# A change to a kernel

A Trainium2 kernel in Tile. Each change is traced through the code before it is run; then its result is given, and at the end why.

## The inputs

From the reference program:

~~~python
D_MODEL = 1024
BATCH = 1
SEQ = 256
DEPTH = 2
CHUNK = 64
N_A_LAYERS = max(1, DEPTH // 2)
N_B_LAYERS = DEPTH - N_A_LAYERS
GLA_HEADS = 4
GLA_DK = D_MODEL // 2 // GLA_HEADS
GLA_DV = D_MODEL // GLA_HEADS
GLA_GATE_RANK = 16
GLA_GATE_TAU = 16.0
GLA_HK = GLA_HEADS * GLA_DK
GLA_HV = GLA_HEADS * GLA_DV
GLA_IN = 2 * GLA_HK + 2 * GLA_HV + GLA_GATE_RANK
DIFF_HEADS = 8
DIFF_DH = D_MODEL // (2 * DIFF_HEADS)
DIFF_DV = 2 * DIFF_DH
DIFF_QK = DIFF_HEADS * DIFF_DH
Q_BLOCK = 128
REL_BUCKETS = 32
REL_MAX_DIST = 128
MOE_GROUPS = 4
MOE_EXPERTS_PER_GROUP = 4
MOE_EXPERTS = MOE_GROUPS * MOE_EXPERTS_PER_GROUP
MOE_TOPK = 2
MOE_FF = D_MODEL // 2
DEEPNORM_ALPHA = (2.0 * DEPTH) ** 0.25
DEEPNORM_BETA = (8.0 * DEPTH) ** -0.25
LN_EPS = 1e-5
NEG_INF = -1e30
D_CONV = 256
CONV_GROUPS = 4
CONV_WIDTH = 3
D_GMLP = 256
GMLP_HEADS = 4
GMLP_HEAD_DIM = D_GMLP // GMLP_HEADS
GMLP_CHUNK = 128
HEAD_DIM = 64
NSA_HEADS = 8
NSA_KV_HEADS = 2
NSA_GROUP = NSA_HEADS // NSA_KV_HEADS
def setup_inputs(seed=0):
    out = dict(first_inputs(seed))
    for name, value in second_inputs(seed + 1).items():
        if name != "x":
            out[name + "_2"] = value
    return out
def setup_inputs(seed=0):
    import zlib
    import numpy as np
    out = dict(_drawn_inputs(seed))
    spreads = {}
    factors = {'b_lam_k1': 8.0, 'b_lam_q2': 8.0, 'b_g_sub': 3.939, 'ck_b1_2': 2.935}
    for name, (base, spread) in spreads.items():
        noise = np.random.default_rng([zlib.crc32(name.encode()), seed]).standard_normal(out[name].shape)
        drawn = base * np.exp(spread * noise) if base else spread * noise
        out[name] = jnp.asarray(drawn.astype(out[name].dtype))
    for name, factor in factors.items():
        out[name] = (out[name] * factor).astype(out[name].dtype)
    return out
~~~

## The kernel

This version passes the check below. Parts that the changes do not touch are left out, as marked.

~~~python
import math
from contextlib import ExitStack
import concourse.bass as bass
import concourse.tile as tile
from concourse import mybir
from concourse.masks import make_identity
from concourse._compat import with_exitstack
F32 = mybir.dt.float32
F32R = mybir.dt.float32r
BF16 = mybir.dt.bfloat16
I32 = mybir.dt.int32
AF = mybir.ActivationFunctionType
# ... lines 13 to 16 left out
P = 128
T = 256
D = 1024
NK = D // P
# ... lines 21 to 37 left out
def block_kernel(ctx: ExitStack, tc: tile.TileContext, A: dict, out: bass.AP, stop=None, cap=CAP):
    nc = tc.nc
    V, S, G, PE = nc.vector, nc.scalar, nc.gpsimd, nc.tensor
    def pool(stack, **kw):
        return stack.enter_context(tc.tile_pool(**kw))
    def phase_pool(stack, name, bufs=1):
        return pool(stack, name=name, bufs=bufs, reuse_waits="tile")
    const = pool(ctx, name="const", bufs=1)
    stream = pool(ctx, name="stream", bufs=1)
    base = pool(ctx, name="base", bufs=1)
    tiny = pool(ctx, name="tiny", bufs=2)
    psum = pool(ctx, name="psum", bufs=2, space=PSUM)
    dram = pool(ctx, name="dram", bufs=1, space=DRAM)
    uid = [0]
    def nm(s):
        uid[0] += 1
        return f"{s}_{uid[0]}"
    def ps(tag):
        return psum.tile([P, 512], F32, tag=tag, name=nm(tag), bufs=4 if tag == "acc" else 2)
    next_unit = [0]
    behind = []
    def unit(sub=V):
# ... lines 60 to 63 left out
        else:
            r = stream.tile([P, UNIT], F32, tag="raw", name=f"raw{u}", bufs=RAW)
            nc.sync.dma_start(r, A["wts"][u])
        hi = stream.tile([P, UNIT], F32R, tag="hi", name=f"hi{u}", bufs=HL)
        lo = stream.tile([P, UNIT], F32R, tag="lo", name=f"lo{u}", bufs=HL)
        for c in range(2):
            s = slice(c * UNIT // 2, (c + 1) * UNIT // 2)
            for ins in split(hi[:, s], lo[:, s], r[:, s], sub):
                queue_behind(ins)
        return hi, lo
    def queue_behind(ins):
        for b in behind:
            if b.ins.engine == ins.ins.engine:
                tc.add_manual_dep(ins.ins, b.ins.name,
                                  mybir.DependencyInfo(mybir.DependencyClass.NoSync, mybir.DependencyReason.DATA),
                                  reason="issue order")
    def mm3(o, lh, ll, rh, rl, start, stop):
        PE.matmul(o, lh, rh, start=start, stop=False)
        PE.matmul(o, lh, rl, start=False, stop=False)
        return PE.matmul(o, ll, rh, start=False, stop=stop)
    def split(hi, lo, src, sub=V):
        return [S.copy(hi, src), sub.tensor_tensor(lo, src, hi, op=ALU.subtract)]
    def row_bcast(eng, dst, src, offset, n):
        eng.dma_start(dst, bass.AP(tensor=src.tensor, offset=src.offset + offset, ap=[[0, dst.shape[0]], [1, n]]))
    x32 = base.tile([P, NK, T], F32, tag="x32", name="x32_0")
    first = stream.tile([P, UNIT], F32, tag="raw", name="raw0", bufs=RAW)
    for q in range(2):
        nc.sync.dma_start(x32[:, q * 4:q * 4 + 4, :], A["xT"][:, q * 4:q * 4 + 4, :])
        nc.sync.dma_start(first[:, q * 1024:q * 1024 + 1024], A["wts"][0][:, q * 1024:q * 1024 + 1024])
    ident = const.tile([P, P], F32, name="ident")
    make_identity(nc, ident)
    io = const.tile([P, P], F32, name="io")
    G.iota(io, pattern=[[1, P]], base=1, channel_multiplier=0, allow_small_or_imprecise_dtypes=True)
# ... lines 97 to 104 left out
    V.tensor_scalar(upper, jp, 0.0, None, op0=ALU.is_gt)
# ... lines 106 to 108 left out
    V.tensor_scalar(lower64, jp, 0.0, None, op0=ALU.is_lt)
# ... lines 110 to 115 left out
    V.tensor_scalar(mask_ge, jp, 0.0, None, op0=ALU.is_ge)
# ... lines 117 to 124 left out
    V.tensor_scalar(cmp_neg, cmp_end, 0.0, NEG, op0=ALU.is_gt, op1=ALU.mult)
    cmp_01 = const.tile([P, 2, 15], F32, name="cmp_01")
    V.tensor_scalar(cmp_01, cmp_end, 0.0, None, op0=ALU.is_le)
    halves_of = const.tile([P, 2, 31], F32, name="halves_of")
    for i in range(2):
        V.tensor_tensor(halves_of[:, i, :], ident[:, i * 64:i * 64 + 31], ident[:, i * 64 + 32:i * 64 + 63], op=ALU.add)
    base_e = const.tile([P, 4], F32, name="base_e")
    G.memset(base_e, math.e)
    def load_router(layer):
        rw = const.tile([P, NK, 20], F32, tag="route_w", name=nm("route_w"))
        rb = const.tile([P, 20], F32, tag="route_b", name=nm("route_b"))
        tc.keep_in_program_order(S.dma_start(rw, A["route_w"][layer]))
        row_bcast(S, rb, A["route_b"], layer * 20, 20)
        return rw, rb
    def rsqrt(dst, var, n):
        t = tiny.tile([P, 4], F32, tag="rs", name=nm("rs"), bufs=4)
        V.tensor_scalar(t[:, :n], var, EPS, None, op0=ALU.add)
        G.tensor_tensor(dst, t[:, :n], mhalf[:, :n], op=ALU.pow)
    def neg_scores(out, neg_max, p, bias):
        V.tensor_tensor_reduce(out, p, bias, scale=-1.0, scalar=3e38, op0=ALU.add, op1=ALU.min, accum_out=neg_max)
    ax = base.tile([P, 2, D], F32, name="ax")
    def new_pair():
        return (base.tile([P, NK, T], F32R, tag="xh", name=nm("xh")),
                base.tile([P, NK, T], F32R, tag="xl", name=nm("xl")))
    ln_idx = [0]
    def load_gb():
        i = ln_idx[0]
        ln_idx[0] += 1
        gb = base.tile([P, 2, D], F32, tag="gb", name=nm("gb"))
# ... lines 154 to 160 stand in the diff
            if tb:
                with tc.issue_after(self.last.ins):
                    return self._high(tb)
            return self._high(tb)
        def _high(self, tb):
            with tc.high_priority(200):
                return self._rows(tb)
        def _rows(self, tb):
            r, accs = ax[:, tb, :], self.accs[tb]
            halves = [slice(h * 512, (h + 1) * 512) for h in range(2)]
            sums = tiny.tile([P, 2], F32, tag="lns", name=nm("lns"))
            sq = tiny.tile([P, 1], F32, tag="lnq", name=nm("lnq"))
            mean = tiny.tile([P, 1], F32, tag="lnm", name=nm("lnm"))
# ... lines 174 to 182 stand in the diff
            with first:
                for h, sl in enumerate(halves):
                    V.scalar_tensor_tensor(accs[h], r[:, sl], mean, self.gb[:, 0, sl], op0=ALU.add, op1=ALU.mult)
            V.tensor_scalar(var, sq, 1.0 / D, EPS, op0=ALU.mult, op1=ALU.add)
            self.alone = [square, G.tensor_tensor(rs, var, mhalf[:, :1], op=ALU.pow)]
            with second:
                for h, sl in enumerate(halves):
                    self.last = V.scalar_tensor_tensor(r[:, sl], accs[h], rs, self.gb[:, 1, sl],
                                                       op0=ALU.mult, op1=ALU.add)
            return r
        def transposed(self, tb, r, put):
            for q in range(2):
                pt = ps("acc")
                for i in range(4):
                    k = q * 4 + i
                    PE.transpose(pt[:, i * P:(i + 1) * P], r[:, k * P:(k + 1) * P], ident)
                last = put((slice(None), slice(q * 4, q * 4 + 4), slice(tb * P, tb * P + P)),
                    pt.rearrange("p (a b) -> p a b", a=4))
            return last
    def ln_to_T(ln):
        pair = new_pair()
        def step(tb, second=None):
            r = ln.rows(tb)
            if second:
                behind[:] = ln.alone[1:]
                second()
            with tc.high_priority(200):
                behind[:] = ln.transposed(tb, r, lambda sl, p: split(pair[0][sl], pair[1][sl], p))
# ... lines 211 to 217 left out
    def mm_B(o, x, u, cb):
        wh, wl = u
        for k in range(NK):
            s = slice(k * 256 + cb * P, k * 256 + cb * P + P)
            mm3(o[:, :T], wh[:, s], wl[:, s], x[0][:, k, :], x[1][:, k, :], k == 0, k == NK - 1)
    def mm_A(o, x, u, tb, half=None, late=False):
        wh, wl = u
        ts_ = slice(tb * P, tb * P + P)
        n = 256 if half is None else 512
        blocks = [(kk, kk + (4 * half if half else 0)) for kk in range(UNIT // n)]
# ... lines 228 to 230 left out
        for i, ((kk, k), (part, w)) in enumerate(terms):
            last = PE.matmul(o[:, :n], x[part][:, k, ts_], w[:, kk * n:kk * n + n],
                             start=i == 0 and blocks[0][1] == 0,
                             stop=i == len(terms) - 1 and blocks[-1][1] == NK - 1)
        return last
    def out_proj(y, us, tb, accs, first=0, start=True, stop=True):
        ts_ = slice(tb * P, tb * P + P)
        for n, (wh, wl) in enumerate(us):
            order = [(kb, h, p) for kb in range(2) for h in range(2) for p in ((0, wh), (0, wl), (1, wh))]
            if n == 0:
                order.sort(key=lambda o: o[2][0])
            if n == len(us) - 1:
                order.sort(key=lambda o: o[1])
            for i, (kb, h, (part, w)) in enumerate(order):
                k = first + n * 2 + kb
                s = slice(kb * 1024 + h * 512, kb * 1024 + h * 512 + 512)
                PE.matmul(accs[h], y[part][:, k, ts_], w[:, s],
                          start=start and n == 0 and not any(o[1] == h for o in order[:i]),
                          stop=stop and n == len(us) - 1 and not any(o[1] == h for o in order[i + 1:]))
    def rows_to_T(r, y, tb, k0, nk, tags):
        for q in range(0, nk, 4):
            n = min(4, nk - q)
            pt = ps(tags[(q // 4) % len(tags)])
            for i in range(n):
                PE.transpose(pt[:, i * P:(i + 1) * P], r[:, (q + i) * P:(q + i + 1) * P], ident)
            sl = (slice(None), slice(k0 + q, k0 + q + n), slice(tb * P, tb * P + P))
            last = split(y[0][sl], y[1][sl], pt[:, :n * P].rearrange("p (a b) -> p a b", a=n))
        return last
    def gla():
        with ExitStack() as st:
# ... lines 261 to 263 left out
            for q in range(4):
                sl = (slice(None), slice(q * 2, q * 2 + 2), slice(None))
                split(x[0][sl], x[1][sl], x32[sl])
            wlr = c.tile([P, NK, 16], F32, name="wlr")
            S.dma_start(wlr, A["gla_lr"])
            wg2 = c.tile([33, 512], F32, name="wg2")
            V.memset(wg2, 0.0)
            S.dma_start(wg2[0:16, :], A["a_w_gate2"][0])
            S.dma_start(wg2[32:33, :], A["a_b_gate"])
# ... lines 273 to 275 left out
            pk = [ps("acc"), ps("acc")]
            for half in range(2):
                for tb in range(2):
                    mm_A(pk[tb], x, us[half], tb, half)
            pl = ps("ma")
            for k in range(NK):
                PE.matmul(pl[:16, :T], wlr[:, k, :], x32[:, k, :], start=k == 0, stop=k == NK - 1)
            S.copy(lrT[0:16, :], pl[:16, :T])
            v = [c.tile([P, D], F32, tag=f"v{tb}", name=f"v{tb}") for tb in range(2)]
            def values(h):
                us = [unit(), unit()]
                po = [ps("ma"), ps("mb")]
                for half in range(2):
                    for tb in range(2):
                        mm_A(po[tb], x, us[half], tb, half)
# ... lines 291 to 294 left out
            y = c.tile([P, 2, D], F32, name="y")
            zs = y[:, 0, :].rearrange("p (a b) -> p a b", a=2)
            t = y[:, 1, :].rearrange("p (a b) -> p a b", a=2)
            for tb in range(2):
                z = ps("acc")
# ... lines 300 to 303 left out
            S.activation(t, t, AF.Exp, scale=-1.0)
# ... lines 305 to 307 left out
            for tb in range(2):
                after = ps("acc")
                PE.matmul(after, lower64, la[:, tb, :], start=True, stop=True)
                S.activation(kd[:, tb, :], after, AF.Exp, scale=1.0 / 16.0)
                V.tensor_tensor(kd[:, tb, :], pk[tb], kd[:, tb, :], op=ALU.mult)
            dec = c.tile([P, 4, 4], F32, name="dec")
            pd = ps("acc")
# ... lines 315 to 318 left out
            S.activation(dec.rearrange("p a b -> p (a b)"), pd[:, :16], AF.Exp, scale=1.0 / 16.0)
# ... lines 320 to 322 left out
            for i in range(2):
                u = unit()
                for cb in range(2):
                    o = ps(("ma", "mb")[cb])
# ... lines 327 to 329 left out
            tc.keep_in_program_order(S.dma_start(ax, A["x"].rearrange("o (t p) d -> p (o t) d", p=P)))
# ... lines 331 to 334 left out
            gb = load_gb()
            sg = c.tile([P, 2, D], F32, name="sg")
# ... lines 337 to 339 left out
            def norm(tb):
                ss = tiny.tile([P, 4], F32, tag="ss", name=nm("ss"))
                rs = tiny.tile([P, 4], F32, tag="rs4", name=nm("rs4"))
                for h in range(4):
                    sl = slice((h % 2) * 256, (h % 2) * 256 + 256)
                    S.activation(y[:, tb, h * 256:(h + 1) * 256], po[tb][h // 2][:, sl], AF.Square, scale=1.0 / 16.0,
                                 accum_out=ss[:, h:h + 1])
                rsqrt(rs, ss, 4)
                V.tensor_tensor(sg[:, tb, :], sg[:, tb, :], gn, op=ALU.mult)
                for h in range(4):
                    sl = slice((h % 2) * 256, (h % 2) * 256 + 256)
# ... lines 351 to 354 left out
            def new_keys(tb):
                for hp in range(2):
                    pkv = [ps(("ma", "mb")[hp]) for _ in range(2)]
                    added[tb, hp] = pkv
                    for i in range(2):
                        h = hp * 2 + i
                        for half in range(2):
                            pt = slice(half * 64, half * 64 + 64)
                            last = PE.matmul(pkv[half][:, i * 256:(i + 1) * 256], kd[pt, tb, h * P:(h + 1) * P],
                                             v[tb][pt, h * 256:(h + 1) * 256], start=True, stop=True)
                return last
            def gate(ch, hf):
                tb, half = divmod(ch, 2)
                if hf == 0:
                    gates[ch] = ps("acc")
                last = mm_A(gates[ch], x, ur[half * 2 + hf], tb, hf)
                if hf == 1:
                    S.activation(sg[:, tb, half * 512:(half + 1) * 512], gates[ch], AF.Silu)
                return last
            def read(ch):
                tb, half = divmod(ch, 2)
                pt = slice(half * 64, half * 64 + 64)
                if half == 0:
                    po[tb] = [ps("acc"), ps("acc")]
                cur = w.tile([P, 4, 256], F32, tag="state", name=nm("state"))
                for hp in range(2):
                    pkv = added[tb, hp][half]
                    if ch == 0:
                        V.tensor_copy(cur[:, hp * 2:hp * 2 + 2, :].rearrange("p a b -> p (a b)"), pkv)
                    else:
                        for i in range(2):
                            h = hp * 2 + i
                            V.scalar_tensor_tensor(cur[:, h, :], state[0][:, h, :], dec[:, h, ch:ch + 1],
                                                   pkv[:, i * 256:(i + 1) * 256], op0=ALU.mult, op1=ALU.add)
                for h in range(4):
                    last = PE.matmul(po[tb][h // 2][pt, (h % 2) * 256:(h % 2) * 256 + 256],
                                     qT[:, h, ch * 64:(ch + 1) * 64], cur[:, h, :], start=True, stop=True)
                state[0] = cur
                return last
            gates, yTs = {}, []
            def turn(tb):
                yT = [c.tile([P, NK, P], F32R, tag=t, name=nm("yT")) for t in (f"v{tb}", ("la", "kd")[tb])]
                yTs.append(yT)
                behind[:] = rows_to_T(y[:, tb, :], yT, 0, 0, NK, ("ma", "mb"))
# ... lines 399 to 402 left out
            last = None
            for piece, *args in pieces:
                with (tc.issue_after(last.ins) if last else ExitStack()):
                    ins = piece(*args)
                last = ins or last
            us += [unit(), unit()]
            accs = []
            for tb in range(2):
                if tb:
                    turn(1)
                accs.append([ps("acc"), ps("acc")])
                out_proj(yTs[tb], us, 0, accs[tb])
            return LN(gb, accs), scratch, router
    def moe(layer, ln, wr, rb):
        XX = new_pair()
        xT = base.tile([P, NK, T], F32, tag="x32", name=nm("x32"))
        Xr = [[t[:, tb * 4:(tb + 1) * 4, :].rearrange("p a b -> p (a b)") for tb in range(2)] for t in XX]
        with ExitStack() as st:
            c = phase_pool(st, f"moe{layer}")
            w = phase_pool(st, f"moew{layer}", 2)
            sel_iota = io
            if cap != P:
                sel_iota = c.tile([P, P], F32, name="sel_iota")
                V.tensor_copy(sel_iota, io)
                V.memset(sel_iota[:, cap:], -1.0)
            oh = c.tile([P, 2, 4], F32, name="oh")
            posp = c.tile([P, 2, 4], F32, name="posp")
# ... lines 430 to 432 left out
            cnti = c.tile([P, 1], I32, name="cnti")
            def first_max(eq, val, mx):
                m = tiny.tile([P, 1], F32, tag="fm", name=nm("fm"))
                V.tensor_scalar(eq, val, mx, None, op0=ALU.is_equal)
                V.tensor_tensor(eq, eq, rev, op=ALU.mult)
                V.reduce_max(m, eq, axis=AX)
                return V.tensor_scalar(eq, eq, m, None, op0=ALU.is_equal)
            routed, chosen = {}, []
            def logits(tb):
                pl = ps("ma")
                for k in range(NK):
                    PE.matmul(pl[:, :20], xT[:, k, tb * P:(tb + 1) * P], wr[:, k, :], start=k == 0, stop=k == NK - 1)
                return pl
            def route(tb, pl):
                lg = c.tile([P, 20], F32, name=nm("lg"))
                V.tensor_tensor(lg, pl[:, :20], rb, op=ALU.add)
# ... lines 449 to 451 left out
                pp = ps("ma")
                for t in range(tb + 1):
                    PE.matmul(pp[:, 0:4], upper if t == tb else ones, oh[:, t, :], start=t == 0, stop=t == tb)
                V.scalar_tensor_tensor(posp[:, tb, :], pp[:, 0:4], 1.0, oh[:, tb, :], op0=ALU.add, op1=ALU.mult)
                routed[tb] = (lg, gmax)
            def slots(tb, g):
                return V.tensor_scalar(Pm[:, tb, g, :], sel_iota, posp[:, tb, g:g + 1], None, op0=ALU.is_equal)
            def weigh(tb):
# ... lines 460 to 481 left out
                V.scalar_tensor_tensor(pr2, oh1, -2.0, pr, op0=ALU.mult, op1=ALU.add)
                V.reduce_max(m2, pr2, axis=AX)
                first_max(oh2, pr2, m2)
                V.tensor_tensor(oh1, oh1, oh2, op=ALU.add)
                V.tensor_tensor(m1, m1, m2, op=ALU.add)
# ... lines 487 to 492 left out
            def group_weights(Pg, g, tag, bank="acc"):
                p = ps(bank)
                for tb in range(2):
                    PE.matmul(p[:, 0:4], Pg(tb).bitcast(F32), comb[:, tb, g, :], start=tb == 0, stop=tb == 1)
                cs = w.tile([P, 4], F32, tag="cs" + tag, name=nm("cs"))
                V.tensor_copy(cs, p[:, 0:4])
                return cs
            def group_PT(Pg, tag, bank="acc"):
                p = ps(bank)
                for tb in range(2):
                    PE.transpose(p[:, tb * P:(tb + 1) * P], Pg(tb).bitcast(F32), ident)
                PT = w.tile([P, T], F32R, tag="PT" + tag, name=nm("PT"))
                S.copy(PT, p[:, :T])
                return PT
            def gather(Pg, rows, banks=("acc", "acc")):
                p = [ps(banks[h]) for h in range(2)]
                for h in range(2):
                    sl = slice(h * 512, (h + 1) * 512)
                    for tb in range(2):
                        for i in range(2):
                            PE.matmul(p[h], Pg(tb), Xr[i][tb][:, sl], start=tb + i == 0, stop=tb + i == 2)
                    (S.copy if h == 0 else V.tensor_copy)(rows[:, sl], p[h])
            def gathered_T(rows, put, banks=("acc", "acc")):
                for h in range(2):
                    pt = ps(banks[h])
                    for j in range(4):
# ... lines 519 to 542 stand in the diff
                        sl = slice(h * 512, (h + 1) * 512)
                        V.tensor_tensor(ax[:, tb, sl], ax[:, tb, sl], res[tb][h], op=ALU.add)
            def hidden_T(h):
                p = ps("acc")
                for i in range(4):
                    PE.transpose(p[:, i * P:(i + 1) * P], h[:, i * P:(i + 1) * P], ident)
                return hidden_parts(p)
            def hidden_parts(p):
                hh = w.tile([P, 4, P], F32R, tag="hh", name=nm("hh"))
                hl = w.tile([P, 4, P], F32R, tag="hl", name=nm("hl"))
# ... lines 553 to 562 stand in the diff
                        order.sort(key=lambda o: o[1])
                    for fb, half in order:
                        f = n * 2 + fb
                        s = slice(fb * 1024 + half * 512, fb * 1024 + half * 512 + 512)
                        mm3(ycur[0][half], hh[:, f, :], hl[:, f, :], dh[:, s], dl[:, s],
                            e % 4 == 0 and f == 0, e % 4 == 3 and f == 3)
                if e % 4 == 3 and PT is not None:
                    add(scatter(PT, *y_parts(ycur[0], *y_tile())))
            middle = []
            def GU(xg, tag, us=None):
                o = ps(tag)
                for half in range(2):
                    wh, wl = us[half] if us else unit()
                    terms = [(kk, p) for kk in range(4) for p in ((0, wh), (0, wl), (1, wh))]
                    if us:
                        terms.sort(key=lambda t: t[1][0])
                    for i, (kk, (part, weights)) in enumerate(terms):
                        last = PE.matmul(o, xg[part][:, half * 4 + kk, :], weights[:, kk * 512:kk * 512 + 512],
                                  start=half == 0 and i == 0, stop=half == 1 and i == len(terms) - 1)
                    middle[half:] = [last]
                return o
            def prepare(g):
                Pg = lambda tb: Pm[:, tb, g, :]
                if g:
                    for tb in range(2):
                        slots(tb, g)
                rows = base.tile([P, D], F32, tag="x32", name=nm("xrow"))
                gather(Pg, rows)
                return rows, Pg
            gathered = []
            def prepared(rows, Pg):
                res = [w.tile([P, NK, P], F32R, tag=f"xg{i}", name=nm("xg")) for i in range(2)]
                def put(ks, p):
                    gathered[:] = split(res[0][:, ks, :], res[1][:, ks, :], p)
                gathered_T(rows, put)
                return res, Pg
            u0 = [unit(G)]
            lgs = []
            def parts(tb, sub, *ahead):
                behind[:] = ahead
                for ins in split(Xr[0][tb], Xr[1][tb], ax[:, tb, :], sub):
                    queue_behind(ins)
            for tb in range(2):
                with tc.high_priority(200):
                    r = ln.rows(tb)
                    if tb:
                        parts(0, G, *ln.alone)
                    act = ln.transposed(tb, r, lambda sl, p: S.copy(xT[sl], p))
                    if tb:
                        with tc.issue_after(ln.last.ins):
                            route(0, lgs[0])
                            slots(0, 0)
                        behind[:] = chosen
                        u0.append(unit())
                    lgs.append(logits(tb))
            parts(1, G, act)
            with tc.high_priority(200):
                route(1, lgs[1])
                slot = slots(1, 0)
            behind[:] = [act, slot]
# ... lines 623 to 628 stand in the diff
                if e % 4 == 0:
                    xg, Pg = nxt
                pg_ = GU(xg, "ma", None if e else u0)
                with tc.issue_after(middle[0].ins):
                    if e == 0:
                        for tb in range(2):
                            weigh(tb)
                            queue_behind(S.mul(ax[:, tb, :], ax[:, tb, :], ALPHA))
                        pc = ps("acc")
                        for tb in range(2):
                            PE.matmul(pc[:, 0:4], ones, oh[:, tb, :], start=tb == 0, stop=tb == 1)
                        V.reduce_max(cnt, pc[:, 0:4], axis=AX)
                        V.tensor_copy(cnti, cnt)
                    if e % 4 == 0:
                        cs = group_weights(Pg, g, "")
                        PT = group_PT(Pg, "")
                if pend:
                    hT = hidden_T(pend[1])
                sgt = w.tile([P, 512], F32, tag="sg", name=nm("sg"))
                S.activation(sgt, pg_, AF.Silu)
                if e % 4 == 3 and g < 3:
                    nxt = prepare(g + 1)
                pu_ = GU(xg, "mb")
                h = w.tile([P, 512], F32, tag="h", name=nm("h"))
# ... lines 653 to 710 stand in the diff
        c = base.tile([32, 2048], F32, tag="gb", name="relb")
        tab, oneh, rows = c[:, 0:8], c[:, 512:896], c[0:8, 1024:1408]
        tc.keep_in_program_order(S.dma_start(tab, A["rel_table"]))
        S.dma_start(oneh, A["buckets"])
        p = ps("acc")
        PE.matmul(p[0:8, :384], tab, oneh, start=True, stop=True)
        S.copy(rows, p[0:8, :384])
        S.dma_start(once, rows)
        S.dma_start(scratch, bass.AP(tensor=once.tensor, offset=once.offset, ap=[[0, P], [384, 8], [1, 384]]))
        return scratch
    def diff(scratch, ln):
        x, ln_step = ln_to_T(ln)
        with ExitStack() as st:
            c = phase_pool(st, "diff")
            w = phase_pool(st, "diffw", 2)
            Tb = c.tile([P, 8, 256], F32, name="Tb")
            ks = [c.tile([P, 2, 2, T], F32, tag=f"ks{hq}", name=f"ks{hq}") for hq in range(2)]
            qz = {}
            wTs = c.tile([P, 8, 3, P], F32, name="wTs")
            v = c.tile([P, 2, D], F32, name="v")
            def proj_v(h, lead=None):
                us = [unit()]
                if not lead:
                    us.append(unit(G))
                for tb in range(2):
                    if lead:
                        lead(tb, None if tb else lambda: us.append(unit(G)))
                    o = ps("acc")
                    for half in range(2):
                        mm_A(o, x, us[half], tb, half, lead is not None and half == 0)
                    last = S.copy(v[:, tb, h * 512:(h + 1) * 512], o)
                return tc.issue_after(last.ins)
# ... lines 743 to 745 left out
            with after:
                S.dma_start(Tb, bass.AP(tensor=scratch.tensor, offset=scratch.offset + 127,
                                        ap=[[8 * 384 - 1, P], [384, 8], [1, 256]]))
                for i, n in enumerate(("b_lam_q1", "b_lam_k1", "b_lam_q2", "b_lam_k2")):
                    row_bcast(S, lm[:, i, :], A[n], 0, 64)
                row_bcast(S, gsub, A["b_g_sub"], 0, P)
            V.memset(Tb[0:64, :, 192:256], NEG)
            lsum = c.tile([P, 2], F32, name="lsum")
            for i in range(2):
                lsc = w.tile([P, 64], F32, tag="lsc", name=nm("lsc"))
                V.scalar_tensor_tensor(lsc, lm[:, 2 * i, :], 1.0, lm[:, 2 * i + 1, :], op0=ALU.mult, op1=ALU.mult,
                                       accum_out=lsum[:, i:i + 1])
# ... lines 758 to 760 left out
            V.tensor_scalar(lam, lam, LAMBDA_INIT, None, op0=ALU.add)
            V.tensor_scalar(gsub, gsub, 1.0 - LAMBDA_INIT, None, op0=ALU.mult)
            def proj_qk(i, j, cb, u):
                o = ps("acc")
                mm_B(o, x, u, cb)
                if i % 2 == 0:
# ... lines 767 to 770 left out
                    for par in range(2):
                        rows = slice(par * 64, par * 64 + 64)
                        S.mul(qz[j, i // 2][rows, par, cb, :], o[rows, :T], 0.125)
                else:
                    copy = V.tensor_copy if (i, j) == (3, 1) else S.copy
                    copy(ks[j][:, i // 2, cb, :], o[:, :T])
# ... lines 777 to 781 left out
            def fill_v(tb):
                if tb == 0:
                    held["v"] = [unit(), unit()]
                o = ps("acc")
                for half in range(2):
                    mm_A(o, x, held["v"][half], tb, half)
                S.copy(v[:, tb, 512:1024], o)
            xs = base.tile([P, 2 * D], F32, tag="x32", name=nm("xs"))
            waiting = [xs[:, 1024:1280], xs[:, 1280:1536], xs[:, 0:512], xs[:, 512:1024]]
            sums = [c.tile([P, 2], F32, name=f"sum{n}") for n in range(4)]
            prs = {}
            def scores(hq, t, i):
                qb, first = t // 2, hq * 4 + t % 2
                nk = P * (qb + 1)
                if i == 0:
                    pr, sm = waiting[t].rearrange("p (a b) -> p a b", a=2), sums[t]
# ... lines 798 to 801 left out
                p = ps("ma")
                for o in range(2):
                    PE.matmul(p[:, o * nk:(o + 1) * nk], qz[hq, i][:, t % 2, o, qb * P:(qb + 1) * P],
                              ks[hq][:, i, o, :nk], start=True, stop=True)
                for o in range(2):
                    neg_scores(pr[:, o, :], mx[:, o:o + 1], p[:, o * nk:(o + 1) * nk], Tb[:, first + 2 * o, 256 - nk:])
                for o in range(2):
                    S.activation(pr[:, o, :], pr[:, o, :], AF.Exp, scale=-1.0, bias=mx[:, o:o + 1],
                                 accum_out=sm[:, o:o + 1])
                V.reciprocal(sm, sm)
                if i == 1:
                    V.tensor_scalar(sm, sm, lam, None, op0=ALU.mult)
                    for o in range(2):
                        act = S.activation(pr[:, o, :], pr[:, o, :], AF.Copy, scale=sm[:, o:o + 1])
                        last = V.scalar_tensor_tensor(pr[:, o, :], waiting[t].rearrange("p (a b) -> p a b", a=2)[:, o, :],
                                               sums[t][:, o:o + 1], pr[:, o, :], op0=ALU.mult, op1=ALU.subtract)
                    prs[hq, t] = pr
                    return [act, last]
            def weights_T(hq, t, bank="mb"):
# ... lines 821 to 824 left out
                for i in range(n):
                    last = PE.transpose(pt[:, i * P:(i + 1) * P],
                                        pr[:, i // (qb + 1), (i % (qb + 1)) * P:(i % (qb + 1) + 1) * P], ident)
                S.copy(wTs[:, first:first + 3:2, qb:qb + qb + 1, :],
                       pt[:, :n * P].rearrange("p (a b c) -> p a b c", a=2, b=qb + 1))
                return tc.issue_after(last.ins)
            gb = load_gb()
            router = load_router(1)
            yh = [Tb[:, 0:4, :].rearrange("p (a b) c -> p a (b c)", a=2), xs.rearrange("p (a b) -> p a b", a=4)[:, 0:2, :]]
            yTs = []
            def values(hq, bank):
                p = [ps(bank), ps(bank)]
                for qb in range(2):
                    for i in range(4):
                        h = hq * 4 + i
                        for kb in range(qb + 1):
                            last = PE.matmul(p[qb][:, i * P:(i + 1) * P], wTs[:, h, qb + kb, :],
# ... lines 842 to 844 left out
                    for i in range(4):
                        S.activation(yh[hq][:, qb, i * P:(i + 1) * P], p[qb][:, i * P:(i + 1) * P], AF.Square,
                                     scale=128.0 ** -0.5, accum_out=ss[:, i:i + 1])
                    rsqrt(rs, ss, 4)
                    for i in range(4):
                        V.scalar_tensor_tensor(yh[hq][:, qb, i * P:(i + 1) * P], p[qb][:, i * P:(i + 1) * P],
                                               rs[:, i:i + 1], gsub, op0=ALU.mult, op1=ALU.mult)
                return tc.issue_after(last.ins)
            def values_T(hq):
                yTs.append([c.tile([P, 4, T], F32R, tag=f"ks{hq}", name=f"yh{hq}"),
                            c.tile([P, 4, T], F32R, tag="qz", name=f"yl{hq}", bufs=2)])
                for qb in range(2):
                    last = rows_to_T(yh[hq][:, qb, :], yTs[hq], qb, 0, 4, ("mb",))
# ... lines 858 to 885 left out
            accs = [[ps("acc"), ps("acc")] for _ in range(2)]
# ... lines 887 to 907 left out
    def ffn(ln):
        x, ln_step = ln_to_T(ln)
        with ExitStack() as st:
# ... lines 911 to 913 left out
                return (w.tile([P, T], F32R, tag="hh", name=nm("hh"), bufs=4),
                        w.tile([P, T], F32R, tag="hl", name=nm("hl"), bufs=4))
            def down(f, hT, dw, tb):
                fb = f % 2
                for h in range(2):
                    s = slice(fb * 1024 + h * 512, fb * 1024 + h * 512 + 512)
                    mm3(accs[tb][h], hT[0][:, tb * P:(tb + 1) * P], hT[1][:, tb * P:(tb + 1) * P],
                        dw[0][:, s], dw[1][:, s], f == 0, f == nf - 1)
# ... lines 922 to 931 left out
            def rows_gu(ug, uu, tb, late=False):
                pg, pu = ps("ma"), ps("mb")
                mm_A(pg, x, ug, tb, None, late)
                mm_A(pu, x, uu, tb)
                with tc.high_priority(400):
                    sg = w.tile([P, 256], F32, tag="sg", name=nm("sg"))
# ... lines 938 to 941 left out
            def rows_T(h, hTs, tb, tag):
# ... lines 943 to 946 left out
                for fb in range(2):
                    last = split(hTs[fb][0][:, ts_], hTs[fb][1][:, ts_], pt[:, fb * P:(fb + 1) * P])
# ... lines 949 to 954 left out
            gb = load_gb()
            accs = [[ps("acc") for _ in range(2)] for _ in range(2)]
# ... lines 957 to 961 left out
            for pair in range(1, FF_PAIRS - 1):
                ug, uu = unit(), unit()
                dw = None
                for fb in range(2):
                    f = pair * 2 + fb
                    pg, pu = ps("ma"), ps("mb")
                    mm_B(pg, x, ug, fb)
                    mm_B(pu, x, uu, fb)
                    sg = w.tile([P, T], F32, tag="sg", name=nm("sg"))
# ... lines 971 to 973 left out
                    hT = h_pair(f)
# ... lines 975 to 994 left out
    def mixer(l, ln):
        x, ln_step = ln_to_T(ln)
        with ExitStack() as st:
# ... lines 998 to 1022 left out
                o = ps("ma")
                mm_A(o, x, us[0], tb, None, True)
                S.copy(vv[:, tb, :], o[:, :256])
                pgs.append(ps("mb"))
# ... lines 1027 to 1033 left out
            for i in range(2):
                o = ps(("ma", "mb")[i])
                mm_B(o, x, uc, i)
                for par in range(2):
                    rows = slice(par * 64, par * 64 + 64)
                    for g in range(2):
                        a = o[g * 64:(g + 1) * 64, par:T]
                        src = bass.AP(tensor=a.tensor, offset=a.offset, ap=[a.ap[0], [16, 2], [2, 8], [16, 15]])
# ... lines 1042 to 1055 left out
                o = ps("acc")
# ... lines 1057 to 1060 left out
                p = ps("ma")
# ... lines 1062 to 1072 left out
                p = ps("mb")
# ... lines 1074 to 1084 left out
                o = ps("acc")
# ... lines 1086 to 1092 left out
            p = ps("acc")
# ... lines 1094 to 1100 left out
            p = ps("acc")
# ... lines 1102 to 1111 left out
                o = ps("acc")
# ... lines 1113 to 1137 left out
            p = ps("ma")
# ... lines 1139 to 1144 left out
            p = ps("mb")
# ... lines 1146 to 1156 left out
                o = ps("acc")
# ... lines 1158 to 1162 left out
                    p = ps("acc")
# ... lines 1164 to 1181 left out
                pc = ps("ma")
# ... lines 1183 to 1200 left out
                pt = ps("mb")
# ... lines 1202 to 1209 left out
            def scores(n):
# ... lines 1211 to 1214 left out
                p = [ps("ma"), ps("ma")]
# ... lines 1216 to 1222 left out
                for g in range(2):
# ... lines 1224 to 1230 left out
                    for i in range(per):
                        S.activation(pr3[:, i, :], pr3[:, i, :], AF.Exp, scale=-1.0, bias=mx[:, i:i + 1],
                                     accum_out=ss[:, i:i + 1])
# ... lines 1234 to 1241 left out
                pt = ps("mb")
# ... lines 1243 to 1252 left out
                    oacc[qb] = ps("acc").rearrange("p (a b) -> p a b", a=4)
# ... lines 1254 to 1263 left out
            gb = load_gb()
# ... lines 1265 to 1288 left out
            accs = [[None, None], [None, None]]
            def out_part(tb, h, k):
                if k == 0:
                    accs[tb][h] = ps("acc")
# ... lines 1293 to 1338 left out
    try:
# ... lines 1340 to 1356 left out
        for tb in range(2):
            r = ln.rows(tb)
            for h in range(2):
                sl = slice(h * 512, (h + 1) * 512)
# ... lines 1361 to 1363 left out
def _layout(inputs):
# ... lines 1365 to 1369 left out
    def halves(w):
        n = w.shape[1] // 512
        return w.reshape(2, 4, P, n, 512).transpose(3, 0, 2, 1, 4).reshape(2 * n, P, UNIT)
    def rows(w):
# ... lines 1374 to 1418 left out
    at = 0
# ... lines 1420 to 1463 left out
def kernel(**inputs):
# ... lines 1465 to 1469 left out
    A = {k[3:]: nc.dram_tensor(k, a.shape, mybir.dt.from_np(a.dtype), kind="ExternalInput").ap()
# ... lines 1471 to 1476 left out
~~~

## The check

Each version is built for the chip and then run in the instruction-level simulator with its race detector on. The run must end, and the outputs must be finite and agree with the reference within bounds. A version can fail by a data race, a semaphore race, a deadlock, NaN or inf, wrong values, a read of memory that it has not written, or a refusal by the build. The simulator fills memory that was never written with NaN and refuses most reads of bytes that still belong to an earlier tile. Tile gives a tile its slot at its first write; tiles of one tag take their slots in the order in which the code first writes them, while other ready work may be reordered; a deadlock over slots is found when the kernel is built.

## Change 1, to the kernel above

~~~diff
--- before.py
+++ after.py
@@ -154,7 +154,8 @@
         row_bcast(S, gb.rearrange("p a b -> p (a b)"), A["lnp"], i * 2 * D, 2 * D)
         return gb
     class LN:
-        def __init__(self, gb, accs, scale=1.0, ahead=()):
+        def __init__(self, gb, accs, scale=1.0, ahead=(), then=None):
+            self.then = then
             self.gb, self.accs, self.scale = gb, accs, scale
             self.last, self.ahead = None, ahead
         def rows(self, tb):
@@ -174,9 +175,10 @@
             var = tiny.tile([P, 1], F32, tag="lnv", name=nm("lnv"))
             rs = tiny.tile([P, 1], F32, tag="rstd", name=nm("rstd"))
             unread = base.tile([P, D], BF16, tag="unread", name=nm("unread"))
-            for h, sl in enumerate(halves):
-                V.scalar_tensor_tensor(r[:, sl], accs[h], self.scale, r[:, sl], op0=ALU.mult, op1=ALU.add,
-                                       accum_out=sums[:, h:h + 1])
+            with tc.issue_after(self.then.ins) if self.then else ExitStack():
+                for h, sl in enumerate(halves):
+                    V.scalar_tensor_tensor(r[:, sl], accs[h], self.scale, r[:, sl], op0=ALU.mult, op1=ALU.add,
+                                           accum_out=sums[:, h:h + 1])
             V.tensor_scalar(mean, sums[:, 0:1], sums[:, 1:2], -1.0 / D, op0=ALU.add, op1=ALU.mult)
             square = S.activation(unread, r, AF.Square, bias=mean, accum_out=sq)
             first, second = [tc.issue_after(i.ins) for i in self.ahead] if self.ahead and tb == 0 else [ExitStack()] * 2
@@ -519,24 +521,25 @@
                         k = h * 4 + j
                         PE.transpose(pt[:, j * P:(j + 1) * P], rows[:, k * P:(k + 1) * P], ident)
                     put(slice(h * 4, h * 4 + 4), pt.rearrange("p (a b) -> p a b", a=4))
-            hidden_last = []
+            hidden_last, y_last = [], []
             def y_parts(yacc, yh, yl):
                 for h in range(2):
                     sl = slice(h * 512, (h + 1) * 512)
-                    split(yh[:, sl], yl[:, sl], yacc[h])
+                    y_last[:] = split(yh[:, sl], yl[:, sl], yacc[h])
                 return yh, yl
             def y_tile():
                 t = base.tile([P, 2, D], F32R, tag="x32", name=nm("yhl"))
                 return t[:, 0, :], t[:, 1, :]
             def scatter(PT, yh, yl, banks=("acc", "acc")):
-                res = []
+                res = [[ps(banks[h]) for h in range(2)] for tb in range(2)]
                 for tb in range(2):
-                    res.append([ps(banks[h]) for h in range(2)])
                     for h in range(2):
-                        sl = slice(h * 512, (h + 1) * 512)
-                        PE.matmul(res[tb][h], PT[:, tb * P:(tb + 1) * P], yh[:, sl], start=True, stop=False)
-                        PE.matmul(res[tb][h], PT[:, tb * P:(tb + 1) * P], yl[:, sl], start=False, stop=True)
+                        put_back(res[tb][h], PT, tb, yh, yl, h)
                 return res
+            def put_back(o, PT, tb, yh, yl, h):
+                sl = slice(h * 512, (h + 1) * 512)
+                PE.matmul(o, PT[:, tb * P:(tb + 1) * P], yh[:, sl], start=True, stop=False)
+                return PE.matmul(o, PT[:, tb * P:(tb + 1) * P], yl[:, sl], start=False, stop=True)
             def add(res):
                 for tb in range(2):
                     for h in range(2):
@@ -553,10 +556,12 @@
                 hidden_last[:] = split(hh.rearrange("p a b -> p (a b)"), hl.rearrange("p a b -> p (a b)"), p)
                 return hh, hl
             ycur = [None]
-            def down(e, hh, hl, PT):
+            def down(e, hh, hl, PT, between=None):
                 if e % 4 == 0:
                     ycur[0] = [ps("acc"), ps("acc")]
                 for n in range(2):
+                    if n and between:
+                        between()
                     dh, dl = unit()
                     order = [(fb, half) for fb in range(2) for half in range(2)]
                     if e == 15 and n == 1:
@@ -623,6 +628,52 @@
             gb = load_gb()
             nxt = prepared(*prepare(0))
             behind[:] = [act, gathered[1]]
+            def overflow(h):
+                n_max = nc.values_load(cnti[0:1, 0:1], min_val=0, max_val=T)
+                with tc.If(n_max > cap):
+                    for g in range(4):
+                        Pf = c.tile([P, 2, P], F32R, tag="Pf", name=nm("Pf"))
+                        io2 = w.tile([P, P], F32, tag="sg", name=nm("io2"))
+                        V.tensor_scalar(io2, io, float(cap), None, op0=ALU.add)
+                        for tb in range(2):
+                            V.tensor_scalar(Pf[:, tb, :], io2, posp[:, tb, g:g + 1], None, op0=ALU.is_equal)
+                        Pg = lambda tb: Pf[:, tb, :]
+                        cs = group_weights(Pg, g, "f", "ma")
+                        PT = group_PT(Pg, "f", "mb")
+                        x32g = c.tile([P, NK, P], F32, tag="x32g", name=nm("x32g"))
+                        rows = c.tile([P, D], F32, tag="wt", name=nm("wt"))
+                        gather(Pg, rows, ("ma", "mb"))
+                        gathered_T(rows, lambda ks, p: V.tensor_copy(x32g[:, ks, :], p), ("ma", "mb"))
+                        yacc = [ps("ma"), ps("mb")]
+                        for e in range(g * 4, g * 4 + 4):
+                            gu = []
+                            for which in range(2):
+                                o = ps(("ma", "mb")[which])
+                                src = (A["moe_w_gate"], A["moe_w_up"])[which]
+                                for k in range(NK):
+                                    wt = c.tile([P, D], F32, tag="wt", name=nm("wt"))
+                                    nc.sync.dma_start(wt[:, :512], src[layer, e, k * P:(k + 1) * P, :])
+                                    PE.matmul(o, x32g[:, k, :], wt[:, :512], start=k == 0, stop=k == NK - 1)
+                                gu.append(o)
+                            sgt = w.tile([P, 512], F32, tag="sg", name=nm("sg"))
+                            S.activation(sgt, gu[0], AF.Silu)
+                            hf = c.tile([P, D], F32, tag="wt", name=nm("hf"))
+                            V.scalar_tensor_tensor(hf[:, :512], sgt, cs[:, e % 4:e % 4 + 1], gu[1], op0=ALU.mult, op1=ALU.mult)
+                            p = ps("ma")
+                            for i in range(4):
+                                PE.transpose(p[:, i * P:(i + 1) * P], hf[:, i * P:(i + 1) * P], ident)
+                            hT = w.tile([P, 4, P], F32, tag="sg", name=nm("hTf"))
+                            V.tensor_copy(hT.rearrange("p a b -> p (a b)"), p)
+                            for f in range(4):
+                                wt = c.tile([P, D], F32, tag="wt", name=nm("wt"))
+                                nc.sync.dma_start(wt, A["moe_w_down"][layer, e, f * P:(f + 1) * P, :])
+                                for half in range(2):
+                                    PE.matmul(yacc[half], hT[:, f, :], wt[:, half * 512:(half + 1) * 512],
+                                              start=e % 4 == 0 and f == 0, stop=e % 4 == 3 and f == 3)
+                        t = [w.tile([P, D], F32R, tag=f"xg{i}", name=nm("yf")) for i in range(2)]
+                        add(scatter(PT, *y_parts(yacc, *t), ("ma", "mb")))
+                return hidden_T(h)
+            rest = []
             pend = None
             for e in range(16):
                 g = e // 4
@@ -653,58 +704,21 @@
                 V.scalar_tensor_tensor(h, sgt, cs[:, e % 4:e % 4 + 1], pu_, op0=ALU.mult, op1=ALU.mult)
                 if e % 4 == 3 and g < 3:
                     nxt = prepared(*nxt)
-                if pend:
+                if e == 15:
+                    down(pend[0], *hT, None, lambda: rest.append(overflow(h)))
+                elif pend:
                     down(pend[0], *hT, pend[2])
                 pend = (e, h, PT)
-            hT = hidden_T(pend[1])
-            down(15, *hT, None)
+            down(15, *rest[0], None)
             behind[:] = hidden_last
             y = y_parts(ycur[0], *y_tile())
-            n_max = nc.values_load(cnti[0:1, 0:1], min_val=0, max_val=T)
-            with tc.If(n_max > cap):
-                for g in range(4):
-                    Pf = c.tile([P, 2, P], F32R, tag="Pf", name=nm("Pf"))
-                    io2 = w.tile([P, P], F32, tag="h", name=nm("io2"))
-                    V.tensor_scalar(io2, io, float(cap), None, op0=ALU.add)
+            accs = [[ps("acc") for h in range(2)] for tb in range(2)]
+            with ExitStack() as order:
+                for h in range(2):
                     for tb in range(2):
-                        V.tensor_scalar(Pf[:, tb, :], io2, posp[:, tb, g:g + 1], None, op0=ALU.is_equal)
-                    Pg = lambda tb: Pf[:, tb, :]
-                    cs = group_weights(Pg, g, "f", "ma")
-                    PT = group_PT(Pg, "f", "mb")
-                    x32g = c.tile([P, NK, P], F32, tag="x32g", name=nm("x32g"))
-                    rows = c.tile([P, D], F32, tag="wt", name=nm("wt"))
-                    gather(Pg, rows, ("ma", "mb"))
-                    gathered_T(rows, lambda ks, p: V.tensor_copy(x32g[:, ks, :], p), ("ma", "mb"))
-                    yacc = [ps("acc"), ps("acc")]
-                    for e in range(g * 4, g * 4 + 4):
-                        gu = []
-                        for which in range(2):
-                            o = ps(("ma", "mb")[which])
-                            src = (A["moe_w_gate"], A["moe_w_up"])[which]
-                            for k in range(NK):
-                                wt = c.tile([P, D], F32, tag="wt", name=nm("wt"))
-                                nc.sync.dma_start(wt[:, :512], src[layer, e, k * P:(k + 1) * P, :])
-                                PE.matmul(o, x32g[:, k, :], wt[:, :512], start=k == 0, stop=k == NK - 1)
-                            gu.append(o)
-                        sgt = w.tile([P, 512], F32, tag="sg", name=nm("sg"))
-                        S.activation(sgt, gu[0], AF.Silu)
-                        h = w.tile([P, 512], F32, tag="h", name=nm("h"))
-                        V.scalar_tensor_tensor(h, sgt, cs[:, e % 4:e % 4 + 1], gu[1], op0=ALU.mult, op1=ALU.mult)
-                        p = ps("ma")
-                        for i in range(4):
-                            PE.transpose(p[:, i * P:(i + 1) * P], h[:, i * P:(i + 1) * P], ident)
-                        hT = w.tile([P, 4, P], F32, tag="sg", name=nm("hTf"))
-                        V.tensor_copy(hT.rearrange("p a b -> p (a b)"), p)
-                        for f in range(4):
-                            wt = c.tile([P, D], F32, tag="wt", name=nm("wt"))
-                            nc.sync.dma_start(wt, A["moe_w_down"][layer, e, f * P:(f + 1) * P, :])
-                            for half in range(2):
-                                PE.matmul(yacc[half], hT[:, f, :], wt[:, half * 512:(half + 1) * 512],
-                                          start=e % 4 == 0 and f == 0, stop=e % 4 == 3 and f == 3)
-                    t = [w.tile([P, D], F32R, tag=f"xg{i}", name=nm("yf")) for i in range(2)]
-                    add(scatter(PT, *y_parts(yacc, *t), ("ma", "mb")))
-            accs = scatter(pend[2], *y)
-        return LN(gb, accs)
+                        last = put_back(accs[tb][h], PT, tb, *y, h)
+                        order.enter_context(tc.issue_after(last.ins))
+        return LN(gb, accs, then=y_last[1])
     def rel_bias():
         once = dram.tile([8, 384], F32, name="bias_once")
         scratch = dram.tile([P, 8, 384], F32, name="bias_dram")
~~~

### Trace

1. The diff, hunk by hunk.
 - `LN.__init__` gains `then`.
 - `rows` wraps the two first `V.scalar_tensor_tensor` (read `accs[h]`, read and write `ax`) in `tc.issue_after(self.then.ins)`.
 - `y_parts` records its last split in `y_last`.
 - `scatter` calls `ps` for all four tiles first and uses the new `put_back`.
 - `down` gains `between`, called ahead of the second `unit()`.
 - The overflow block becomes `overflow(h)`: `io2` moves from tag "h" to "sg", the expert's hidden rows from "h" to "wt" (`hf`), `yacc` from two "acc" banks to one "ma" and one "mb", and it ends with `hidden_T(h)`.
 - At e == 15 `down(14)` calls the overflow between its halves.
 - The final scatter runs h outer, tb inner, in nested `issue_after`, and `LN` gets `then=y_last[1]`.

2. `then`. Is `y_last[1]` a V instruction created before its use? The list is `[S.copy(...), sub.tensor_tensor(...)]` with sub=V, so index 1 is the V subtract of h=1. The last call of `y_parts` is `y = y_parts(ycur[0], *y_tile())`, after the overflow, so the entry belongs to the final y. `rows` runs later, in the next stage. The edge goes from a later V instruction to an earlier one, and `accs` already depends on both splits through `put_back`. No cycle. For tb=1 the outer `issue_after(self.last.ins)` also points to an earlier V instruction. LNs built by `gla` pass no `then` and get an empty `ExitStack`.

3. `scatter`. Four `ps("acc")` calls ahead of any write: can they exhaust four slots while `ycur` holds two? The slot comes at the first write, and the writes keep the old order (0,0), (0,1), (1,0), (1,1). `y_parts` has already been emitted and reads both `ycur` banks, so they free with nothing later needed. The overflow form takes two "ma" and two "mb" tiles, which equals `bufs` 2 each. `add` reads them all. Closed.

4. Names in the moved block. `overflow` binds its own g, cs, PT, Pg, rows, x32g, yacc and hT, so the outer `PT` used by the last `put_back` is still that of e=12. The parameter h is expert 15's tile; the block writes `hf`, so h is not rebound. The lambda runs at once inside `down`, before `for h in range(2)` rebinds the outer name. `rest[0]` is the (hh, hl) pair, filled before `down(15, *rest[0], None)`. `cnti`, `posp` and `comb` come from routing and from `weigh` at e=0, long before.

5. "ma" and "mb" inside the If, two slots each. At entry, `pg_` of e=15 has its reader `S.activation(sgt, pg_, AF.Silu)` and `pu_` its reader, the h product, both emitted earlier.
 - Group 0: `group_weights` takes ma and copies out; `group_PT` takes mb and copies out; `gather` takes one of each; `gathered_T` takes one of each.
 - e=0: gu0 (ma), gu1 (mb), then p (ma). `yacc[0]` is first written at f=0, as the third of these ma tiles. gu0 was released by the Silu, so it takes that slot. `yacc[1]` takes the other mb slot.
 - e=1: gu0 needs the ma slot that p held, released by `V.tensor_copy(hT..., p)`. gu1 needs the mb slot of the old gu1, released by `hf`. The new p needs gu0's slot, released by Silu. Only one ma slot circulates while `yacc[0]` holds the other, and no step needs two at once.
 - e=2 and e=3 repeat this. After e=3 `y_parts` reads yacc, and `scatter` needs two ma: p's slot, already copied out, and yacc's.
 - Group 3 ends the same way; `add` frees all.
 No slot cycle.

6. Accumulation bits. The `yacc` group stays open while other ma and mb tiles use start=True, and `ycur` stays open across the whole If. The Trainium skill's PSUM page says a first matmul clears the bits of its whole 2 KiB bank over the quadrants written. Each `ps` tile is [P,512] F32 = 2048 bytes, one bank, and 4+2+2 = 8 banks are all separate. The `yacc` starts occur only at `e % 4 == 0 and f == 0`, once per half. For `ycur` the start flag was at e=12, f=0 and the stop is at e=15, f=3. None of the matmuls in the If goes to an acc bank. The partial sum survives the branch either way.

7. Tag "sg", two slots: io2 is read by both Pf comparisons; sgt is read by `hf`; hT by the down matmuls. Order per expert is sgt then hT, each released before its slot returns. sgt of e=15 outside was read by h before the If.

8. Tag "wt", one slot in c. rows: written by S and V, read by `gathered_T`'s transposes, then released. Gate and up wt tiles: DMA writes, PE reads, 16 times. `hf` waits for the last of those matmuls. Does any later instruction still need a wt tile at that point? sgt and gu[1] are in "sg" and PSUM. `hf` is read by four transposes, all emitted before the first down wt. The `hf[:, :512]` written covers the columns 0..511 that the transposes read. `V.scalar_tensor_tensor` has one PSUM input, `gu[1]`; the others are SBUF, so the skill's rule of one PSUM tensor input for VectorE holds. Closed.

9. Tiles that live across the If. h of e=15 is in tag "h", and the block no longer uses that tag. With the old tag, four groups of io2 and four h tiles each would have hit a reader after the If; the moves to "sg" and "wt" remove that. hh and hl of e=14 are still read by the second half of `down(14)`. `hidden_T(h)` takes the other of two slots, last used by expert 13, whose `down` was emitted at e=14. xg: `yf` uses tags xg0 and xg1; the group 3 readers, both `GU` calls of e=15, are already emitted. [P, D] and [P, NK, P] are the same 4096 bytes. `PTf` and `csf` are tags of their own. x32 is not touched in the block.

10. acc after the If: `ycur` holds two, the transpose bank of `hidden_T(h)` is a third and is released by its split. It needs h, whose writer precedes the If. The PE runs these transposes, then the second half of `down(14)`, then `down(15)`. No acc tile waits for a later one.

11. `unit()` after the branch uses `behind` = [act, gathered[1]], both from before the loop. These edges point backward. `behind[:] = hidden_last` afterwards holds expert 15's split, also earlier than the next units. The hi/lo pair of the first half was read by its matmuls before the If.

12. The last scatter. Writes go (tb0,h0), (tb1,h0), (tb0,h1), (tb1,h1). The first two can take the acc slots outside `ycur`; the third waits for `ycur[0][0]`, read by the h=0 split; the fourth waits for `ycur[0][1]`, read by the h=1 split. Both splits write y and wait only for `down(15)`. The nested `issue_after` edges give each PE matmul the previous `put_back`'s last matmul, which is program order, so they match slot order. `accs[tb][h]` keeps its index meaning, and each tile gets start=True and stop=True once. `LN.rows(0)` reads accs[0][0] and accs[0][1]; both are written.

13. Values. The overflow adds into `ax` before the last group's contribution rather than beside it. `ax` was scaled by ALPHA at e=0, ahead of either. The group 0..2 `add` calls precede the block. Only the position of the overflow terms changes. XX is still intact for `gather`, since the next `new_pair` is in a later stage.

14. Space: no new tag and no larger tile; `hf` fits the 4096-byte "wt" slot, io2 the 2048-byte "sg" slot.

15. Weighing: no fault was found. The riskiest new access is the open `ycur` accumulation, with h and hh/hl of e=14 held across the If. It is closed by `yacc = [ps("ma"), ps("mb")]` keeping the block off acc, and by `hf` in "wt" keeping it off "h". What remains is how the builder treats open work across a branch, which the printed lines do not show to fail. The forecast is a pass.

Verdict before the run: it passes the check (chance of passing: 83 in 100).

### Result

The version passed the check.

## Why change 1 passed

A near version deadlocked:

~~~text
DeadlockException: Deadlock detected!
Tile gb_823_5231 (needed by I-5232, InstDMACopy from kernel.py::87) is waiting for a slot of tag 'gb' of pool 'base' (bufs=1); all of that tag's slots are held by gb_90_1064.
Tile acc_308_3525 (needed by I-3483, BassTileConditionalBlock from kernel.py::633) is waiting for a slot of tag 'acc' of pool 'psum' (bufs=4); only 2 of that tag's slots are held (by acc_280_3177, acc_281_3178), but this control-flow block can't start until as many are free as its body uses.
[cut]
~~~

From that version to this one:

~~~diff
--- before.py
+++ after.py
@@ -645,5 +645,5 @@
                         gather(Pg, rows, ("ma", "mb"))
                         gathered_T(rows, lambda ks, p: V.tensor_copy(x32g[:, ks, :], p), ("ma", "mb"))
-                        yacc = [ps("acc"), ps("acc")]
+                        yacc = [ps("ma"), ps("mb")]
                         for e in range(g * 4, g * 4 + 4):
                             gu = []
~~~

The risky point is where the If now stands: between the halves of `down(14)`, while group 3's two accumulators in `ycur` are open. They are released only by `y_parts(ycur[0], *y_tile())`, after the block. `yacc = [ps("ma"), ps("mb")]` leaves the block's body with no "acc" tile: its other tiles already use ("ma", "mb"), and `hidden_T(h)` lies outside the If. At entry, the earlier "ma" and "mb" tiles have all their readers before the block.

The near version used `[ps("acc"), ps("acc")]`. Its message says the block "can't start until as many are free as its body uses", with two of four slots held by acc_280_3177 and acc_281_3178, likely the two `ycur` tiles. Their release needs `down(15)`, whose input `hidden_T(h)` takes an acc tile first written after the block's acc tiles, so it is behind the block: a cycle. The message does not print the body's count. Two slots were free and two acc tiles are live at a time, so the count evidently exceeds the simultaneous demand in one group; how it is formed is not shown. The gb_823_5231 wait is likely a consequence.

The rule comes from the message, not from a skill page. The kernel before the change also had acc banks in `yacc`, but its If followed `y = y_parts(...)`, whose splits had already released `ycur`.

On a chip. No chip run of this version is shown, and a pass in the simulator leaves that open.

The trace in hindsight. The forecast was right. Steps 5, 6 and 9 decided it: ma and mb are free to recycle, nothing in the If takes acc, and the block's own tiles leave tag "h", where expert 15's `h` stays. Step 15 named the deciding line, but as keeping the block off acc in general; no step stated that a block starts only when its body's slots are free, and step 15 left the builder's treatment of a branch as a guess. The pass and the near message settle that doubt.

Step 13 is false in "before the last group's contribution rather than beside it": the old block also ran `add(...)` into `ax` ahead of `accs = scatter(pend[2], *y)`, so the order of those additions is unchanged.

To carry over. When a conditional block is moved to a point where accumulators stay open across it, check every pool tag its body uses against the slots still held at entry, by the block's whole demand and not by tile-by-tile recycling inside it.
